# A change to a kernel

A Trainium2 kernel in raw Bass. Each change is traced through the code before it is run; then its result is given, and at the end why.

## The inputs

From the reference program:

~~~python
D_MODEL = 1024
BATCH = 1
SEQ = 512
DEPTH = 4
N_MIXERS = 3
EPS = 1e-6
N_POOL_LAYERS = (DEPTH + 2) // 3
N_GDN_LAYERS = (DEPTH + 1) // 3
N_MLA_LAYERS = DEPTH // 3
POOL_WIDTH = 2 * D_MODEL
POOL_WINDOWS = (2, 4, 8, 16)
POOL_GROUP = POOL_WIDTH // len(POOL_WINDOWS)
GDN_HEADS = 8
GDN_DK = 128
GDN_DV = 256
GDN_CONV = 4
GDN_CHUNK = 64
GDN_QK = GDN_HEADS * GDN_DK
GDN_V = GDN_HEADS * GDN_DV
GDN_CONV_CH = 2 * GDN_QK + GDN_V
GDN_IN = 2 * GDN_QK + 2 * GDN_V + 2 * GDN_HEADS
MLA_HEADS = 16
MLA_NOPE = 128
MLA_ROPE = 64
MLA_V = 128
MLA_Q_LORA = 768
MLA_KV_LORA = 512
MLA_QK = MLA_NOPE + MLA_ROPE
MLA_WIDTH = MLA_HEADS * MLA_V
MLA_IN = MLA_Q_LORA + MLA_KV_LORA + MLA_ROPE + MLA_WIDTH
ROPE_THETA = 10000.0
Q_BLOCK = 128
DEPTH_2 = 2
CHUNK = 64
QBLOCK = 128
MAX_STREAM_OFFSET = 4096
D_SSD = D_MODEL
SSD_HEADDIM = 64
SSD_HEADS = D_SSD // SSD_HEADDIM
SSD_GROUPS = 4
D_STATE = 128
SSD_CONV = 4
SSD_CHUNK = CHUNK
D_CONV = D_MODEL
CONF_KERNEL = 31
DIFF_HEADS = 8
def setup_inputs(seed=0):
    out = dict(first_inputs(seed))
    for name, value in second_inputs(seed + 1).items():
        if name != "x":
            out[name + "_2"] = value
    return out
def setup_inputs(seed=0):
    import zlib
    import numpy as np
    out = dict(_drawn_inputs(seed))
    spreads = {}
    factors = {'pool_scale': 3.197,
     'gdn_norm_g': 4.18,
     'mla_q_norm_g': 8.0,
     'mla_kv_norm_g': 8.0,
     'a_conv_b_2': 2.768,
     'a_d_skip_2': 2.899,
     'a_dw_b_2': 5.383,
     'a_ln_w_2': 4.267,
     'a_ln_b_2': 8.0,
     'c_q_norm_w_2': 5.064,
     'c_k_norm_w_2': 4.475,
     'c_lq1_2': 4.045,
     'c_lk1_2': 7.879,
     'c_lk2_2': 8.0,
     'c_subln_w_2': 3.91}
    for name, (base, spread) in spreads.items():
        noise = np.random.default_rng([zlib.crc32(name.encode()), seed]).standard_normal(out[name].shape)
        drawn = base * np.exp(spread * noise) if base else spread * noise
        out[name] = __import__('jax').numpy.asarray(drawn.astype(out[name].dtype))
    for name, factor in factors.items():
        out[name] = (out[name] * factor).astype(out[name].dtype)
    return out
~~~

## The kernel

This version passes the check below. Parts that the changes do not touch are left out, as marked.

~~~python
import math
from contextlib import ExitStack
import numpy as np
SEQ, D = 512, 1024
P = 128
KD = D // P
EPS = 1e-6
RING = 4
# ... lines 9 to 14 stand in the diff
NCH = SEQ // P
NEG = -3.0e37
NEG_RAW = -1.0e30
ROUND = 1.5 * 2.0 ** 23
# ... lines 19 to 64 left out
        pos, before = s["slot"][j]
# ... lines 66 to 70 left out
        b, before, _ = s["tile"][j][m]
# ... lines 72 to 74 left out
        _, _, through = s["tile"][j][m]
# ... lines 76 to 80 left out
        self.at_start, self.after = [], {x: [] for x in flat}
# ... lines 82 to 111 left out
def program(nc, T, out, counts, layers):
# ... lines 113 to 127 left out
        SECTIONS += [(f"{name}{n}", iters, items) for name, iters, items in SLOTS.get(kind, [])]
    W = Stream(SECTIONS)
    top = ExitStack()
    with top:
# ... lines 132 to 137 stand in the diff
            return [Steps(sem(f"{section}_{e}"), counts.setdefault((section, e), {})) for e in engines]
        xT = sb("xT", [P, KD, SEQ])
        xh = sb("xh", [P, KD, SEQ], F32R)
        xl = sb("xl", [P, KD, SEQ], F32R)
# ... lines 142 to 152 left out
        psum = top.enter_context(nc.psum_tensor("psum", [P, 8, SEQ], F32))
# ... lines 154 to 392 left out
                if ss:
                    out["steps"][e] = ss
            return out
        def pool_layer(n, l):
# ... lines 397 to 410 stand in the diff
            tables_in = sem(f"pool_tables_in{n}")
            ae, ve = steps(f"pool{n}", "scalar", "vector")
            def out_at(g, m):
                return (secs[g + 1], 0, (10 if g < 3 else 0) + m // 2, m % 2)
# ... lines 415 to 423 left out
            def scalar(act):
                for g in range(4):
# ... lines 426 to 428 left out
                    for m in range(G):
# ... lines 430 to 437 left out
            def tensor(pe):
                def out_products(g):
                    for m in range(KD):
                        product(pe, *out_at(g, m), yh[:, g % 2], yl[:, g % 2],
                                [ve.at(f"y lo {k}", g) for k in range(G)])
                        if g == 3:
                            behind("tensor", pe, n, m)
                for g in range(4):
# ... lines 446 to 450 left out
                    for m in range(G):
                        product(pe, secs[g], 0, 8 + m // 2, m % 2, ph, pl, [ve.at(f"p lo {k}", g) for k in range(G)])
# ... lines 453 to 455 left out
            def vector(dve):
# ... lines 457 to 469 left out
                def pooled(g, pair):
# ... lines 471 to 487 left out
                    for m in pair:
                        dve.wait_ge(*ve.at(f"p {m}", g))
                        dve.tensor_copy(ph[:, m, :], u[:, m, :]).then_inc(*ve.done(f"p hi {m}"))
                    for m in pair:
                        dve.wait_ge(*ve.at(f"p hi {m}", g))
                        dve.tensor_tensor(pl[:, m, :], u[:, m, :], ph[:, m, :].bitcast(F32), ALU.subtract)\
                           .then_inc(*ve.done(f"p lo {m}"))
                def gated(g, m):
# ... lines 496 to 498 left out
                    dve.scalar_tensor_tensor(out=u[:, m, :], in0=tile(at[0], at[2], at[3]),
                                             scalar=scale[:, g * G + m:g * G + m + 1], in1=gate[:, m, :],
                                             op0=ALU.mult, op1=ALU.mult).then_inc(*taken(at[0], at[2], at[3]))
                    dve.wait_ge(*tile_taken(*at))
                    dve.tensor_copy(yh[:, g % 2, m, :], u[:, m, :]).then_inc(*ve.done(f"y hi {m}"))
                    dve.wait_ge(*ve.at(f"y hi {m}", g))
                    dve.tensor_tensor(yl[:, g % 2, m, :], u[:, m, :], yh[:, g % 2, m, :].bitcast(F32), ALU.subtract)\
# ... lines 506 to 511 left out
                for g in range(4):
                    ve.turn()
                    for m in range(G):
# ... lines 515 to 518 left out
                    for m in range(1, G):
                        take_gate(g, m)
                    for m in range(G):
# ... lines 522 to 539 left out
                          .then_inc(out_stored, 16)
                sp.wait_ge(out_stored, 16 * 2 * NCH)
            return {"sync": sync}
        def even_layer(n, l):
# ... lines 544 to 549 stand in the diff
            ue = sb("e_ue", [P, 2, PADU + SEQ])
            xds = sb("e_xd", [P, 2, NCH, 2 * P])
            xd, xw = xds[:, 0, :, :], xds[:, 1, :, :]
# ... lines 553 to 563 stand in the diff
            expa = sb("e_expa", [P, H])
# ... lines 565 to 585 stand in the diff
            sums = gp[:, 0, :, :]
            pair = [stg[:, 0, 0:2, :], stg[:, 1, 0:2, :], gp[:, 1, :, :]]
            g1, g2 = param("final_g"), param("a_norm_w")
            dtb, alog = param("a_dt_bias"), param("a_a_log")
# ... lines 590 to 609 left out
                return tile(S, j, m)
            def chunks(ap):
                return ap.rearrange("p (c n) -> p c n", c=NCH)
            def heads(ap):
# ... lines 614 to 620 stand in the diff
                dve.wait_ge(*ae.of(f"raw hi {k}"))
                dve.scalar_tensor_tensor(out=rawl[k], in0=xT[:, k, :], scalar=gains[:, k:k + 1],
                                         in1=rawh[k].bitcast(F32), op0=ALU.mult, op1=ALU.subtract)\
                   .then_inc(*ve.done(f"raw lo {k}"))
# ... lines 625 to 638 left out
            def tail_scalar(act, m):
# ... lines 640 to 642 left out
                if m < KD - 1:
                    act.activation(pair[m % 3][:, 0, :], xT[:, m, :], ACT.Square, scale=math.sqrt(EPS))\
# ... lines 645 to 649 left out
                act.activation(rawh[m], xT[:, m, :], ACT.Copy, scale=gains[:, m:m + 1]).then_inc(*ae.done(f"raw hi {m}"))
# ... lines 651 to 659 left out
            def raw_tensor(pe):
                ready = [ve.of(f"raw lo {k}") for k in range(KD)]
                for k in range(KD):
                    for j in range(2):
                        product(pe, S, 0, glu_at(0, j), 0, rawh, rawl, ready, k, k + 1)
# ... lines 665 to 680 left out
            def norms_vector(dve):
# ... lines 682 to 692 left out
                dve.memset(pick[:, :].bitcast(F32), 0.0).then_inc(*ve.done("pick 0"))
                dve.memset(Q[:, :].bitcast(F32), 0.0).then_inc(*ve.done("rows 0"))
                dve.wait_ge(*ve.of("rows 0"))
                dve.tensor_copy(pick[0:16, :], ident[0:16, 0:H]).then_inc(*ve.done("pick hi"))
                dve.tensor_copy(pick[32:48, :], ident[0:16, 0:H]).then_inc(*ve.done("pick lo"))
# ... lines 698 to 729 left out
            def tap(dve, c, k):
# ... lines 731 to 741 left out
                else:
                    dve.wait_ge(*ve.of(f"tap {c} {k - 1 if odd else k - 2}"))
                    out, old = here, here
                    if k >= (EARLY - 1 if odd else TAPS - 1):
                        out = conv31[:, c, :]
                    if odd and k >= EARLY:
                        old = conv31[:, c, :]
# ... lines 749 to 755 left out
            def glu_vector(dve, t, other):
# ... lines 757 to 768 left out
                dve.tensor_tensor(conv31[:, a, :], conv31[:, a, :], wbank(1), ALU.add).then_inc(*ve.done(f"conv {a}"))
# ... lines 770 to 784 left out
            def gate_scalar(act, t):
                for x in range(2):
# ... lines 787 to 789 left out
                    act.activation(zs[:, 2 * t + x, :], bank(j), ACT.Silu).then_inc(*taken(S, j, 0))
            def dt_vector(dve):
                z, e, u, r, q, is0 = (dts[:, a, :] for a in range(6))
                dve.wait_ge(*te.of("z tokens"))
                dve.tensor_tensor(heads(z), heads(wbank(3)[:, 0:64]), dtb.unsqueeze(1).to_broadcast([P, NCH, H]), ALU.add)\
# ... lines 795 to 829 left out
                dve.scalar_tensor_tensor(out=heads(u), in0=gcol[:, 0, :, :], scalar=-1.0,
                                         in1=expa[:, :].unsqueeze(1).to_broadcast([P, NCH, H]), op0=ALU.mult,
# ... lines 832 to 848 left out
                dve.tensor_copy(Q[0:16, :], wbank(3)[0:16, :]).then_inc(*ve.done("rows hi"))
                dve.wait_ge(*ve.of("rows hi"))
                dve.tensor_tensor(Q[32:48, :], wbank(3)[0:16, :], Q[0:16, :].bitcast(F32), ALU.subtract)\
                   .then_inc(*ve.done("rows"))
            def dt_scalar(act, part):
                z, e, u, r, q, is0 = (dts[:, a, :] for a in range(6))
                if part == 0:
                    act.wait_ge(*done(DT))
                    act.activation(zrow[:, :], bank(DT)[0:16, :], ACT.Copy).then_inc(*taken(S, DT, 0))
# ... lines 858 to 872 left out
            def dt_tokens(pe):
                pe.wait_ge(*ae.of("ln first"))
                pe.wait_ge(*free(DT))
                for c in range(NCH):
                    last = pe.transpose(wbank(3)[:, c * H:(c + 1) * H], zrow[:, c * P:(c + 1) * P], ident[0:16, 0:16])
# ... lines 878 to 916 left out
            def work_tensor(pe, i, more, early=None):
# ... lines 918 to 940 left out
                for c in range(3):
# ... lines 942 to 947 left out
                    pe.matmul(wbank(2 + c % 2)[:, 0:2 * P], btok[:, c, :], xw[:, c, :], start=True, stop=True)\
# ... lines 949 to 953 left out
                for h in range(HG):
# ... lines 955 to 958 left out
                    pe.matmul(wbank(h % 2), pick[:, 4 * i + h:4 * i + h + 1].to_broadcast([48, P]), Q[:, :],
# ... lines 960 to 982 left out
            def work_scalar(act, i, between):
                act.wait_ge(*te.of(f"{i} B tokens"))
                act.activation(btok[:, :, :], chunks(wbank(2)), ACT.Copy).then_inc(*ae.done(f"{i} B tokens"))
# ... lines 986 to 1073 left out
            def ln_mean(pe):
                pe.wait_ge(*ae.of(f"{GROUPS - 2} ln y"))
                pe.wait_ge(*ve.of(f"tap 7 {TAPS - 1}"))
                for k in range(KD):
                    last = pe.matmul(wbank(0), ones, conv31[:, k, :], start=k == 0, stop=k == KD - 1)
# ... lines 1079 to 1084 left out
            def ln_scalar(act, part):
# ... lines 1086 to 1088 left out
                if part == 1:
                    for k in range(KD):
# ... lines 1091 to 1093 left out
                        act.activation(sq[:, k % 2, :], conv31[:, k, :], ACT.Square).then_inc(*ae.done(f"square {k}"))
# ... lines 1095 to 1098 left out
            def ln_silu(act, k):
                act.wait_ge(*ve.of(f"normed {k}"))
                act.activation(conv31[:, k, :], conv31[:, k, :], ACT.Silu, scale=lnw[:, k:k + 1], bias=lnb[:, k:k + 1])\
                   .then_inc(*ae.done(f"silu {k}"))
            def yb_rows(k):
                return (xh[:, k, :], xl[:, k, :]) if k < 6 else (yh[:, k - 4, :], yl[:, k - 4, :])
            def ln_hi(act, k):
                act.wait_ge(*ve.of(f"y {k}"))
                act.wait_ge(*done(in_at(3, 5) if k < 6 else OUTA + 7))
                act.activation(yb_rows(k)[0], conv31[:, k, :], ACT.Copy).then_inc(*ae.done(f"yb hi {k}"))
            def ln_centered(dve, k):
                dve.wait_ge(*ae.of("mean"))
                dve.tensor_tensor(conv31[:, k, :], conv31[:, k, :], R[:, :], ALU.subtract)\
                   .then_inc(*ve.done(f"centered {k}"))
            def ln_normed(dve, k):
                dve.wait_ge(*ae.of("1/std"))
                dve.tensor_tensor(conv31[:, k, :], conv31[:, k, :], R[:, :], ALU.mult).then_inc(*ve.done(f"normed {k}"))
            def ln_y(dve, k):
                dve.wait_ge(*ae.of(f"silu {k}"))
                dve.wait_ge(*free(glu_at(k // 2, 4 + k % 2)))
                dve.tensor_tensor(conv31[:, k, :], conv31[:, k, :], zs[:, k, :], ALU.mult).then_inc(*ve.done(f"y {k}"))
            def ln_lo(dve, k):
                dve.wait_ge(*ae.of(f"yb hi {k}"))
                dve.tensor_tensor(yb_rows(k)[1], conv31[:, k, :], yb_rows(k)[0].bitcast(F32), ALU.subtract)\
                   .then_inc(*ve.done(f"yb lo {k}"))
            def tensor(pe):
# ... lines 1125 to 1148 left out
                def end_pieces():
                    hi = [yh[:, k, :] for k in range(4)] + y_rows(2)[0]
                    lo = [yl[:, k, :] for k in range(4)] + y_rows(2)[1]
# ... lines 1152 to 1303 left out
            tails[n] = {"scalar": tail_scalar, "vector": tail_vector}
            x_ready.append([tile_taken(*out3_at(m)) for m in range(KD)])
            return {"sync": sync, "gpsimd": gpsimd, "scalar": scalar, "tensor": tensor, "vector": vector}
        def gdn_layer(n, l):
# ... lines 1308 to 1313 stand in the diff
            qv = sb("g_qv", [P, 3, SEQ])
            kdec = sb("kdec", [P, NCH, P])
            kkc = sb("kkc", [P, NCH, P])
            vb = sb("vb", [P, NCH, DV])
            d1 = sb("d1", [P, NCH, P])
            d2 = sb("d2", [P, NCH, P])
            eg = sb("eg", [P, SEQ])
            N = sb("N", [P, NCH, P])
            A = sb("A", [P, NCH, P])
# ... lines 1323 to 1330 stand in the diff
            gcol = sb("gcol", [P, 4, NCH, H])
            egl = sb("egl", [P, NCH, H])
            gts = sb("g_ts", [P, 8, NCH * H])
            expa = sb("g_expa", [P, H])
# ... lines 1335 to 1354 left out
            halves = {i: [(h, x) for h, x in GDN_OUTS.get(i, [])] for i in range(H)}
            def in_at(i, x):
                return at["V0 V1".split()[x - V0] if x >= V0 else "K" if x == K else "Q", i]
# ... lines 1358 to 1363 left out
            def y_operand(h):
                return yh[:, h % 3], yl[:, h % 3], [ve.of(f"{h} y lo {d}") for d in range(2)]
# ... lines 1366 to 1381 left out
            def gate_vector(dve):
# ... lines 1383 to 1387 left out
                dve.tensor_tensor(zrow[:, :], bank(BA)[0:16, :], R[0:16, :], ALU.mult).then_inc(*taken(S, BA, 0))
                dve.memset(pre[:, :, 0:3], 0.0).then_inc(*ve.done("pads"))
                dve.memset(pick[:, :].bitcast(F32), 0.0).then_inc(*ve.done("pick 0"))
                dve.memset(Ghl[:, :].bitcast(F32), 0.0).then_inc(*ve.done("rows 0"))
                dve.wait_ge(*ve.of("rows 0"))
                dve.tensor_copy(pick[0:8, :], ident[0:8, 0:H]).then_inc(*ve.done("pick hi"))
                dve.tensor_copy(pick[32:40, :], ident[0:8, 0:H]).then_inc(*ve.done("pick lo"))
                dve.wait_ge(*te.of("z tokens"))
                dve.tensor_tensor(heads(z), zt[:, :, 8:16], dtb.unsqueeze(1).to_broadcast([P, NCH, H]), ALU.add)\
# ... lines 1397 to 1424 left out
                dve.scalar_tensor_tensor(out=heads(u), in0=heads(t), scalar=-1.0,
                                         in1=expa[:, :].unsqueeze(1).to_broadcast([P, NCH, H]), op0=ALU.mult,
                                         op1=ALU.mult).then_inc(*ve.done("g"))
                yield
                dve.wait_ge(*te.of("G"))
                dve.tensor_copy(gcol[:, 1, :, :], heads(wbank(0)[:, 64:96])).then_inc(*ve.done("G"))
                dve.wait_ge(*ve.of("G"))
                dve.tensor_tensor(r, wbank(0)[:, 96:128], gcol[:, 1, :, :].rearrange("p c h -> p (c h)"), ALU.subtract)\
                   .then_inc(*ve.done("last-G"))
                yield
                dve.wait_ge(*te.of("G rows"))
# ... lines 1436 to 1439 left out
                dve.wait_ge(*ae.of("exp G"))
                dve.tensor_scalar(gcol[:, 2, :, :], heads(e), -1.0, None, ALU.mult).then_inc(*ve.done("-exp G"))
                yield
            def gate_scalar(act):
# ... lines 1444 to 1457 left out
                act.wait_ge(*ve.of("last-G"))
                act.activation(egl[:, :, :], heads(wbank(0)[:, 96:128]), ACT.Exp).then_inc(*ae.done("exp last"))
                act.activation(e, gcol[:, 1, :, :].rearrange("p c h -> p (c h)"), ACT.Exp).then_inc(*ae.done("exp G"))
                act.activation(gcol[:, 3, :, :].rearrange("p c h -> p (c h)"), r, ACT.Exp)\
                   .then_inc(*ae.done("exp last-G"))
# ... lines 1463 to 1467 left out
            def z_tokens(pe):
                pe.wait_ge(*free(BA))
                for c in range(NCH):
                    last = pe.transpose(wbank(0)[:, c * 16:(c + 1) * 16], zrow[:, c * P:(c + 1) * P], ident[0:16, 0:16])
                last.then_inc(*te.done("z tokens"))
            def g_sums(pe):
# ... lines 1474 to 1477 left out
                pe.matmul(wbank(0)[:, 96:128], ones, gts[:, 2, :], start=True, stop=True).then_inc(*te.done("G"))
            def g_rows(pe):
                pe.wait_ge(*ve.of("last-G"))
# ... lines 1481 to 1483 left out
                last.then_inc(*te.done("G rows"))
# ... lines 1485 to 1508 left out
            def behind_vector(dve, i):
                yield from take_and_taps(dve, V0, i)
                yield from take_and_taps(dve, V1, i)
                if i < H - 1:
# ... lines 1513 to 1527 left out
            def q_square(act, i):
# ... lines 1529 to 1531 left out
                act.activation(qsq, stream(QQ, i), ACT.Square, scale=math.sqrt(DV * 128 * EPS))\
                   .then_inc(*ae.done(f"{i} q square"))
            def work_tensor(pe, i, more):
# ... lines 1535 to 1561 left out
                pe.matmul(wbank(3), pick[:, i:i + 1].to_broadcast([40, P]), Ghl[:, :], start=True, stop=True)\
                  .then_inc(*te.done(f"{i} G row"))
# ... lines 1564 to 1571 left out
                pe.wait_ge(*ae.of(f"{i} exp G row"))
# ... lines 1573 to 1595 left out
                for s in range(3):
                    pe.wait_ge(*ve.of(f"{i} U8" if s == 0 else f"{i} U join {s - 1}"))
                    if s < 2:
                        four(0, N, U, f"join {s}")
                        four_transposes(2, U, f"U transposed {s}")
                    else:
                        quarters(0, N[HI, :, LO], U[HI, :, HI], "join 2")
                        quarters(2, U[LO, :, LO], None, "U transposed 2")
                    more(f"join {s}")
# ... lines 1605 to 1617 left out
                pe.wait_ge(*ve.of(f"{i} U join 2"))
                for c in range(NCH):
                    if c:
# ... lines 1621 to 1623 left out
                        if c == 1:
                            pe.wait_ge(*ve.of(f"{i} q exp G"))
# ... lines 1626 to 1646 left out
            def work_scalar(act, i):
                hi = [in_at(i, V1)]
                if i < H - 1:
# ... lines 1650 to 1652 left out
                if i < H - 1:
# ... lines 1654 to 1663 left out
                act.activation(eg[:, :], wbank(3), ACT.Exp).then_inc(*ae.done(f"{i} exp G row"))
# ... lines 1665 to 1690 left out
                if i < H - 1:
# ... lines 1692 to 1700 left out
                if i < H - 1:
# ... lines 1702 to 1708 left out
            def work_vector(dve, i, fill, y_before):
                beta, G, mexp, dec = (gcol[:, q, :, i] for q in range(4))
                dve.wait_ge(*te.of(f"{i} G row"))
                dve.tensor_tensor(d1[:, :, :], chunks(wbank(3)), spread(G), ALU.subtract).then_inc(*ve.done(f"{i} d"))
# ... lines 1713 to 1727 left out
                if i == 0:
                    dve.wait_ge(*ae.of("exp last-G"))
# ... lines 1730 to 1732 left out
                dve.tensor_tensor(cS, cE, mexp, ALU.mult).then_inc(*ve.done(f"{i} -beta exp G/ss"))
# ... lines 1734 to 1754 left out
                dve.wait_ge(*ae.of(f"{i} exp G row"))
                dve.tensor_tensor(eg[:, :], stream(QQ, i), eg[:, :], ALU.mult).then_inc(*ve.done(f"{i} q exp G"))
# ... lines 1757 to 1771 left out
                for s in range(3):
                    dve.wait_ge(*te.of(f"{i} join {s}"))
# ... lines 1774 to 1782 left out
                    dve.wait_ge(*ve.of(f"{i} U8" if s == 0 else f"{i} U join {s - 1}"))
                    if s < 2:
                        dve.tensor_tensor(U[:, :, :], U[:, :, :], chunks(wbank(1)), ALU.add)\
                           .then_inc(*ve.done(f"{i} U join {s}"))
                    else:
                        dve.tensor_copy(U[LO, :, HI], quarter(1)).then_inc(*ve.done(f"{i} U join 2"))
                    fill(f"U join {s}")
# ... lines 1790 to 1828 left out
            def y_vector(dve, i, part):
# ... lines 1830 to 1834 left out
                else:
                    d = part - 2
                    dve.wait_ge(*ve.of(f"{i} y {d}"))
                    dve.tensor_copy(yh[:, i % 3, d, :], yf[:, d, :]).then_inc(*ve.done(f"{i} y hi {d}"))
                    dve.wait_ge(*ve.of(f"{i} y hi {d}"))
                    dve.tensor_tensor(yl[:, i % 3, d, :], yf[:, d, :], yh[:, i % 3, d, :].bitcast(F32), ALU.subtract)\
                       .then_inc(*ve.done(f"{i} y lo {d}"))
            SITES = ["kk", "N transposed", "N2", "U2", "N4", "U4", "N8", "U8", "join 0", "joined 0", "join 1", "joined 1",
                     "join 2", "joined 2", "v new 0", "o 0", "kS 1", "v new 1", "o 1", "kS 2", "v new 2", "o 2", "kS 3",
                     "v new 3", "o 3"]
            PIECES = {i: [7] + [2] * 13 + [2, 1] * 5 + [5] for i in (1, 2, 3, 4, H - 1)}
            PIECES[0] = [7] + [2] * 13 + [1] * 10 + [4]
            PIECES_BETWEEN = [7] + [2] * 23 + [5]
            TAKES = {0: {"N2": 1, "U2": 1, "U4": 2, "U8": 2, "Y 0": 2, "U join 0": 2, "Y 1": 1, "U join 1": 1, "Y 2": 1,
                         "U join 2": 1, "v new 0": 1, "state 0": 1, "rhs 1": 1, "v new 1": 1, "state 1": 1,
                         "rhs 2": 1, "v new 2": 1, "v new 3": 1},
                     H - 1: {"N2": 1, "U2": 2, "U4": 2, "U8": 2, "Y 0": 2, "U join 0": 1, "Y 1": 1, "U join 1": 1,
                             "U join 2": 1, "v new 0": 1, "state 0": 1, "rhs 1": 1, "v new 1": 1, "state 1": 1,
                             "rhs 2": 1, "v new 2": 1, "state 2": 1, "rhs 3": 1, "v new 3": 2, "o summed": 2}}
            TAKES_BETWEEN = {"N2": 1, "U2": 1, "U4": 2, "U8": 2, "Y 0": 2, "U join 0": 2, "Y 1": 1, "U join 1": 1,
                             "Y 2": 1, "U join 2": 1, "v new 0": 1, "state 0": 1, "rhs 1": 2, "v new 1": 1,
                             "state 1": 2, "rhs 2": 1, "v new 2": 1, "state 2": 1, "rhs 3": 1, "v new 3": 2,
                             "o summed": 2}
            def tensor(pe):
# ... lines 1859 to 1868 left out
                def pieces(i):
                    tiles = [in_at(i, V1)]
                    if i < H - 1:
# ... lines 1872 to 1882 left out
                    if i < H - 1:
# ... lines 1884 to 1886 left out
                for i in range(H):
                    rest = pieces(i)
                    counts_of = dict(zip(SITES, PIECES.get(i, PIECES_BETWEEN)))
# ... lines 1890 to 1895 left out
                hi, lo, ready = ([t for h in (H - 2, H - 1) for t in (y_operand(h)[a] if a == 2 else
# ... lines 1897 to 1903 left out
            def scalar(act):
                gate_scalar(act)
                for i in range(H):
# ... lines 1907 to 1911 left out
            def vector(dve):
# ... lines 1913 to 1925 left out
                for i in range(H):
# ... lines 1927 to 1934 left out
                for part in range(4):
                    y_vector(dve, H - 1, part)
# ... lines 1937 to 1950 left out
        def rotary_tables(dve, act, st, sa, which, pos_i, cosT, sinT, tmp, inv, engine):
            a, k, m = tmp
            if engine == "vector":
# ... lines 1954 to 1957 left out
                dve.tensor_scalar(k, a, 1.0 / (2 * math.pi), ROUND, ALU.mult, ALU.add).then_inc(*st.done("turns a"))
# ... lines 1959 to 1970 left out
                act.wait_ge(*sa.at("|r|"))
                act.activation(cosT, m, ACT.Sin, scale=-1.0, bias=bias[:, 2:3]).then_inc(*sa.done("cos"))
        def mla_layer(n, l):
            S = f"mla{n}"
# ... lines 1975 to 1984 stand in the diff
            xrot = sb("mla_xrot", [P, SEQ])
            mk = sb("mk", [P, P])
            maskb = sb("maskb", [P, 2, P], BF16)
            identb, causal = maskb[:, 0, :], maskb[:, 1, :]
# ... lines 1989 to 1994 left out
            qn, kn, gs, vt, qr = part(0, 2), part(2, 2), part(4, 2), part(6, 4), one(10)
            prob = work[:, 12 * SEQ:17 * SEQ].rearrange("p (h n) -> p h n", h=2)
            pT = work[:, 17 * SEQ:17 * SEQ + 1280]
            c = [one(t if t < CKV else 10 + t - CKV) for t in range(CKV + CQ)]
# ... lines 1999 to 2006 stand in the diff
            ab, tb, vbs = steps(f"mla_c{n}", "scalar", "tensor", "vector")
            ae, te, ve = steps(S, "scalar", "tensor", "vector")
            x_ready_before = x_ready[-1][-1]
            off_q = [sum(range(t + 1)) * P for t in range(NCH)]
            off_k = [sum(NCH - u for u in range(t)) * P for t in range(NCH)]
            FRONT, BEHIND = MLA_FRONT, MLA_BEHIND
            IN0 = CKV + 1 + CQ
            first, k_at, v_at, q_at, g_at, out_at = [], [IN0], {0: IN0 + 1}, [IN0 + 5], [IN0 + 3], {}
            j = IN0 + 8
            for i in range(PAIRS):
# ... lines 2017 to 2023 left out
                if i < PAIRS - 1:
# ... lines 2025 to 2030 left out
                if i < PAIRS - 1:
# ... lines 2032 to 2040 left out
            def c_slot(t):
                return t if t < CKV else t + 1
# ... lines 2043 to 2045 left out
            def operand(dve, t):
                q = t >= CKV
                hi, lo = (qh[:, t - CKV, :], ql[:, t - CKV, :]) if q else (kh[:, t, :], kl[:, t, :])
                g = gq[:, t - CKV:t - CKV + 1] if q else gkv[:, t:t + 1]
# ... lines 2050 to 2055 left out
            def c_vector(dve):
# ... lines 2057 to 2065 left out
                dve.wait_ge(*tile_done(S, 0, CKV, 0))
                dve.tensor_tensor(krx, tile(S, CKV, 0), R[:, :], ALU.mult).then_inc(*taken(S, CKV, 0))
                c_take(dve, 4)
                dve.wait_ge(*free(CKV))
# ... lines 2070 to 2078 left out
                for t in range(CKV):
# ... lines 2080 to 2082 left out
                for t in range(CKV, CQ + CKV):
# ... lines 2084 to 2092 left out
            def c_factor(act, q):
                t = CKV + CQ - 1 if q else CKV - 1
                act.wait_ge(*tb.at(f"sum {t}"))
                act.activation(Rt[:, :], wbank(int(q)), ACT.Ln, scale=1.0 / ((CQ if q else CKV) * P), bias=bias[:, 0:1])\
# ... lines 2097 to 2103 left out
            def c_scalar(act):
# ... lines 2105 to 2110 left out
                used(act, CKV)
                act.wait_ge(*free(CKV))
                rotate(act, krx)
                used(act, CKV + 1)
                c_factor(act, False)
                c_square(act, 4)
                for t in range(5, CKV + CQ):
# ... lines 2118 to 2130 left out
            def c_sum(pe, t):
                q = t >= CKV
                pe.wait_ge(*ab.at(f"square {t}"))
                pe.matmul(wbank(int(q)), ones, sq[:, t % 2, :], start=t in (0, CKV), stop=t in (CKV - 1, CKV + CQ - 1))\
                  .then_inc(*tb.done(f"sum {t}"))
            def c_tensor(pe):
                nv["first product"](pe, S, 0, 0)
                for j in range(1, CKV + 1 + CQ):
# ... lines 2139 to 2141 left out
                for x, _ in enumerate(k_pieces(pe, 0, [vbs.at(f"c lo {k}") for k in range(CKV)])):
                    if x == 1:
                        c_sum(pe, CKV + CQ - 1)
# ... lines 2145 to 2148 left out
                for _ in q_pieces(pe, 0, [vbs.at(f"c lo {CKV + k}") for k in range(CQ)]):
                    pass
            def k_pieces(pe, i, waits=None):
                for m in range(2):
                    for k in (0, 2):
                        product(pe, S, 0, k_at[i], m, kh, kl, waits, k, k + 2)
                        yield
            def q_pieces(pe, i, waits=None):
                for x in range(3):
                    for k in (0, 2, 4):
                        product(pe, S, 0, q_at[i] + x, 0, qh, ql, waits, k, k + 2)
# ... lines 2160 to 2165 left out
            def v_pieces(pe, i):
                for half in range(2):
                    j = v_at[i] + half
                    q = W.pos(S, j)
                    for t in range(NCH):
# ... lines 2171 to 2175 left out
                        for k in range(2):
                            kk, s, w = 2 * half + k, slice(t * P, (t + 1) * P), slice(k * 4 * P, (k + 1) * 4 * P)
                            pe.matmul(gbank(b), kh[:, kk, s], whi[:, q, w], start=kk == 0, stop=False)
                            pe.matmul(gbank(b), kl[:, kk, s], whi[:, q, w], start=False, stop=False)
                            done = pe.matmul(gbank(b), kh[:, kk, s], wlo[:, q, w], start=False, stop=kk == CKV - 1)
# ... lines 2181 to 2185 left out
            def out_pieces(pe, h):
                for m in range(KD):
                    product(pe, S, 0, out_at[h] + m // 4, m % 4, [yh[:, h % 3, d, :] for d in range(2)],
                            [yl[:, h % 3, d, :] for d in range(2)], [ve.of(f"{h} y lo {d}") for d in range(2)])
                    yield
            def end_pieces(pe):
                hi, lo = ([t[:, h % 3, d, :] for h in (PAIRS - 2, PAIRS - 1) for d in range(2)] for t in (yh, yl))
                ready = [ve.of(f"{h} y lo {d}") for h in (PAIRS - 2, PAIRS - 1) for d in range(2)]
# ... lines 2194 to 2196 left out
            def pieces(pe, i):
# ... lines 2198 to 2201 left out
                if i < PAIRS - 1:
# ... lines 2203 to 2206 left out
                if i < PAIRS - 1:
# ... lines 2208 to 2250 left out
            def work_tensor(pe, i):
                rest = pieces(pe, i)
                last_turn = i == PAIRS - 1
# ... lines 2254 to 2311 left out
            def work_scalar(act, i):
# ... lines 2313 to 2325 left out
                if i < PAIRS - 1:
# ... lines 2327 to 2331 left out
                if i < PAIRS - 1:
# ... lines 2333 to 2335 left out
            def work_vector(dve, i):
                last_turn = i == PAIRS - 1
# ... lines 2338 to 2362 left out
                def split_y(hd):
                    dve.wait_ge(*ve.of(f"{i} y {hd}"))
                    dve.tensor_copy(yh[:, i % 3, hd, :], prob[:, hd, 0:SEQ]).then_inc(*ve.done(f"{i} y hi {hd}"))
                    dve.wait_ge(*ve.of(f"{i} y hi {hd}"))
                    dve.tensor_tensor(yl[:, i % 3, hd, :], prob[:, hd, 0:SEQ], yh[:, i % 3, hd, :].bitcast(F32),
# ... lines 2368 to 2397 left out
            def tensor(pe):
                c_tensor(pe)
                for i in range(PAIRS):
# ... lines 2401 to 2403 left out
            def scalar(act):
                c_scalar(act)
                for i in range(PAIRS):
# ... lines 2407 to 2411 left out
            def vector(dve):
                c_vector(dve)
                for i in range(PAIRS):
# ... lines 2415 to 2429 left out
            nv["then"].append(tables)
            return merge(nv, me)
        def odd_layer(n, l):
            S = f"odd{n}"
# ... lines 2434 to 2439 stand in the diff
            rot, halves = mk[:, 0, :], mk[:, 2, :]
            turned = sb("o_turned", [P, 2, P])
            maskb = sb("o_maskb", [P, 2, P], BF16)
            identb, allowed = maskb[:, 0, :], maskb[:, 1, :]
# ... lines 2444 to 2453 left out
            vT = sb("o_vT", [P, 2, SEQ])
            vt = sb("o_vt", [P, NCH, 2 * P])
            gs = sb("o_gs", [P, 2, SEQ])
            prob = sb("o_prob", [P, 2, 1280])
# ... lines 2458 to 2465 stand in the diff
            wq, wk, subln = param("c_q_norm_w"), param("c_k_norm_w"), param("c_subln_w")
            lams = param("c_lams")
            ab, tb, vbs = steps(f"odd_tables{n}", "scalar", "tensor", "vector")
            ae, te, ve = steps(S, "scalar", "tensor", "vector")
# ... lines 2470 to 2479 left out
            def gate_at(i, d):
                return turn_at(i) + (2 if i < PAIRS - 1 else 0) + d
            def out_at(i, m):
                return S, 0, (32 + 2 * i if i < PAIRS - 1 else 38) + m // 4, m % 4
# ... lines 2484 to 2593 left out
            def pieces(pe, i):
                for j in range(turn_at(i), turn_at(i) + (8 if i < PAIRS - 1 else 2)):
# ... lines 2596 to 2598 left out
                if i == PAIRS - 1:
                    for h in range(PAIRS - 1):
# ... lines 2601 to 2603 left out
            def out_product(pe, h, m):
                product(pe, *out_at(h, m), [yh[:, h, d, :] for d in range(2)], [yl[:, h, d, :] for d in range(2)],
                        [ve.of(f"{h} y lo {d}") for d in range(2)])
            def takes(dve, i):
                if i < PAIRS - 1:
# ... lines 2609 to 2614 left out
                if i < PAIRS - 1:
# ... lines 2616 to 2621 left out
                else:
                    for h in range(PAIRS - 1):
# ... lines 2624 to 2626 left out
            def token_product(pe, h, t):
                S_, _, j, _ = out_at(PAIRS - 1, 4 * h)
# ... lines 2629 to 2632 left out
                for d in range(2):
                    pe.wait_ge(*ve.of(f"{PAIRS - 1} y lo {d}"))
                    ycols, wcols = slice(t * P, (t + 1) * P), slice(d * 4 * P, (d + 1) * 4 * P)
                    pe.matmul(gbank(bk), yh[:, PAIRS - 1, d, ycols], whi[:, q, wcols], start=d == 0, stop=False)
                    pe.matmul(gbank(bk), yl[:, PAIRS - 1, d, ycols], whi[:, q, wcols], start=False, stop=False)
                    last = pe.matmul(gbank(bk), yh[:, PAIRS - 1, d, ycols], wlo[:, q, wcols], start=False, stop=d == 1)
                last.then_inc(*((slot_used[q], 1) if t == NCH - 1 else (tile_ready, 1)))
            def x_to_tokens(pe, k):
                h = k // 4
                pe.wait_ge(*tile_taken(*out_at(PAIRS - 2, k)))
# ... lines 2643 to 2651 left out
            def work_tensor(pe, i):
                rest = pieces(pe, i)
                last_turn = i == PAIRS - 1
# ... lines 2655 to 2746 left out
            def work_scalar(act, i):
                last_turn = i == PAIRS - 1
# ... lines 2749 to 2806 left out
            def work_vector(dve, i):
                last_turn = i == PAIRS - 1
# ... lines 2809 to 2849 left out
                def split_y(hd):
                    dve.wait_ge(*ve.of(f"{i} y gated {hd}"))
                    dve.tensor_copy(yh[:, i, hd, :], gs[:, hd, :]).then_inc(*ve.done(f"{i} y hi {hd}"))
                    dve.wait_ge(*ve.of(f"{i} y hi {hd}"))
                    dve.tensor_tensor(yl[:, i, hd, :], gs[:, hd, :], yh[:, i, hd, :].bitcast(F32), ALU.subtract)\
# ... lines 2855 to 2915 left out
            def tensor(pe):
# ... lines 2917 to 2933 left out
                for i in range(PAIRS):
# ... lines 2935 to 2940 left out
            def scalar(act):
# ... lines 2942 to 2956 left out
                for i in range(PAIRS):
# ... lines 2958 to 2960 left out
            def vector(dve):
# ... lines 2962 to 2979 left out
                for i in range(PAIRS):
                    work_vector(dve, i)
                for m in range(KD):
                    dve.wait_ge(*ae.of(f"x rows {m // 4} {m % 4}"))
                    add_tile(dve, *out_at(PAIRS - 1, m), m)
# ... lines 2985 to 2992 left out
            x_ready.append([tile_taken(*out_at(PAIRS - 1, m)) for m in range(KD)])
# ... lines 2994 to 3002 left out
        for n, (kind, j) in enumerate(plan):
            with ExitStack() as mine:
                area[0] = mine
                stages.append(STAGE[kind](n, j))
            area[0] = top
# ... lines 3008 to 3011 left out
        block = top.enter_context(nc.Block())
# ... lines 3013 to 3067 left out
def gdn_order():
    order = [("ba",), ("K", 0), ("Q", 0), ("V0", 0)]
    for i in range(8):
        order += [("V1", i)] + ([("K", i + 1), ("Q", i + 1)] if i < 7 else []) + [("z", i, 0), ("z", i, 1)]
# ... lines 3072 to 3082 left out
def tiles(w, n=P):
    for c in range(0, w.shape[1], n):
        yield w[:, c:c + n]
def slot_sources(kind, l, A):
# ... lines 3087 to 3095 left out
    if kind == "gdn":
# ... lines 3097 to 3099 left out
        for name, *which in gdn_order():
# ... lines 3101 to 3103 left out
            elif name in ("K", "Q"):
# ... lines 3105 to 3167 left out
    if kind == "odd":
# ... lines 3169 to 3172 left out
        K, Q, V, GATE = 1024, 0, 2048, 3072
        yield from heads(0, K, Q, V)
        for t in range(3):
            yield from heads(t + 1, K)
            yield from heads(t, GATE)
            yield from heads(t + 1, Q, V)
# ... lines 3179 to 3181 left out
def lay_out_weights(layers, A):
    seen, slots = {}, []
    for kind in layers:
# ... lines 3185 to 3188 left out
        for (nk, nm, *_), w in zip(shapes, parts):
            assert w.shape == (nk * P, nm * P), (kind, w.shape, nk, nm)
# ... lines 3191 to 3194 left out
def columns(v):
    v = np.asarray(v, np.float32)
    lead = int(np.prod(v.shape[:-1]))
    return v.reshape(lead, -1, P).transpose(2, 0, 1).reshape(P, -1)
# ... lines 3199 to 3236 left out
def lay_out_parameters(A):
    at, parts = 0, small_parameters(A)
    for name, v in parts.items():
        PARAMS[name] = (at, at + v.shape[1])
        at += v.shape[1]
# ... lines 3242 to 3244 left out
BIASES = (EPS, EPS * 128, math.pi / 2, 1e-5, EPS * EPS, 128 * EPS * EPS, 64 * EPS)
GDN_MASKS = ("upper", "-strict lower", "blocks 16", "join 16", "join 32", "join 64")
def constants():
# ... lines 3248 to 3250 left out
    for s in (16, 32, 64):
        c[f"join {s}"] = (p // (2 * s) == x // (2 * s)) & (p // s % 2 == 0) & (x // s % 2 == 1)
# ... lines 3253 to 3266 left out
def kernel(**inputs):
# ... lines 3268 to 3274 left out
    for _ in range(2):
        nc = bacc.Bacc("TRN2", target_bir_lowering=False, num_devices=1,
                       dynamic_dma_scratch_size=DMA_SCRATCH)
        T = {name: nc.dram_tensor(f"{name}_dram", a.shape, mybir.dt.from_np(a.dtype), kind="ExternalInput").ap()
# ... lines 3279 to 3283 left out
~~~

## The check

Each version is built for the chip and then run in the instruction-level simulator with its race detector on. The run must end, and the outputs must be finite and agree with the reference within bounds. A version can fail by a data race, a semaphore race, a deadlock, NaN or inf, wrong values, a read of memory that it has not written, or a refusal by the build. The simulator fills memory that was never written with NaN and refuses most reads of bytes that still belong to an earlier tile.

## Change 1, to the kernel above

~~~diff
--- before.py
+++ after.py
@@ -9,6 +9,7 @@
 BANKS = 4
 SLOT = 1024
 DMA_SCRATCH = 1024
+ROW, HOME = 512, 128
 LO_PIECE = 256
 WINDOWS = (2, 4, 8, 16)
 PAD = max(WINDOWS)
@@ -132,6 +133,12 @@
         area = [top]
         def sb(name, shape, dt=F32):
             return area[0].enter_context(nc.sbuf_tensor(name, shape, dt))
+        def halves_at(name, shape, apart=0, dt=F32R):
+            n, lead = math.prod(shape[1:]), (HOME + apart) % ROW // 4
+            t = area[0].enter_context(nc.sbuf_tensor(name, [P, lead + 2 * n], dt, align_bytes=ROW))
+            axes = " ".join("abc"[:len(shape) - 1])
+            return [t[:, lead + x * n:lead + (x + 1) * n].rearrange(f"p ({axes}) -> p {axes}",
+                                                                    **dict(zip("abc", shape[1:]))) for x in range(2)]
         def sem(name):
             return top.enter_context(nc.semaphore(name))
         def steps(section, *engines):
@@ -397,14 +404,12 @@
             nv = norm(n, param(f"norm_g{(0, 3)[l]}"), l == 1)
             G = D * 2 // 4 // P
             secs = [f"pool_g{g}_{n}" for g in range(5)]
+            ph, pl = halves_at(f"pool_p{n}", [P, G, SEQ])
             u = sb(f"pool_u{n}", [P, G, SEQ])
             cum = sb(f"pool_cum{n}", [P, 2, PAD + SEQ])
             d = sb(f"pool_d{n}", [P, 2, SEQ])
-            ph = sb(f"pool_ph{n}", [P, G, SEQ], F32R)
-            pl = sb(f"pool_pl{n}", [P, G, SEQ], F32R)
-            yh = sb(f"pool_yh{n}", [P, 2, G, SEQ], F32R)
-            yl = sb(f"pool_yl{n}", [P, 2, G, SEQ], F32R)
             gate = sb(f"pool_g{n}", [P, G, SEQ])
+            yh, yl = halves_at(f"pool_y{n}", [P, 2, G, SEQ])
             head = sb(f"pool_head{n}", [P, 4, PAD])
             onesrow = sb(f"pool_onesrow{n}", [P, SEQ])
             scale = param(f"pool_scale{l}")
@@ -544,6 +549,7 @@
             S = f"even{n}"
             GROUPS, HG, H, TAPS, EARLY = 4, 4, 16, 31, 13
             PADU = TAPS - 1
+            yh, yl = halves_at("e_y", [P, 4, SEQ])
             stg = sb("e_stg", [P, 2, 4, SEQ])
             gp = sb("e_gp", [P, 2, 2, SEQ])
             gains = sb("e_gains", [P, KD])
@@ -553,11 +559,7 @@
             btok = sb("e_btok", [P, NCH, P])
             cbm = sb("e_cbm", [P, NCH, P])
             HS = sb("e_HS", [P, 3, 2 * P])
-            yh = sb("e_yh", [P, 4, SEQ], F32R)
-            yl = sb("e_yl", [P, 4, SEQ], F32R)
-            Q = sb("e_Q", [48, SEQ], F32R)
-            pick = sb("e_pick", [48, H], F32R)
-            zrow = sb("e_zrow", [16, SEQ])
+            zrow = btok[:, :, :].rearrange("p c n -> p (c n)")[0:16, :]
             gcol = sb("e_gcol", [P, 3, NCH, H])
             ecl = sb("e_ecl", [P, H, NCH])
             dts = sb("e_dts", [P, 6, NCH * H])
@@ -565,21 +567,21 @@
             mU = sb("e_mU", [P, P])
             ecs = sb("e_ecs", [P, 2, SEQ])
             Dd = sb("e_D", [P, 2, SEQ])
+            Q = sb("e_Q", [48, SEQ], F32R)
+            pick = sb("e_pick", [48, H], F32R)
             whole = area[0]
             with ExitStack() as until_first_taken:
                 area[0] = until_first_taken
-                rawh, rawl = ([t[:, k, :] for k in range(KD)]
-                              for t in (sb(name, [P, KD, SEQ], F32R) for name in ("e_rawh", "e_rawl")))
+                rawh, rawl = ([t[:, k, :] for k in range(KD)] for t in halves_at("e_raw", [P, KD, SEQ]))
             area[0] = whole
-            conv31 = sb("e_c", [P, KD, SEQ])
-            zs = sb("e_zs", [P, KD, SEQ])
+            conv31, zs = halves_at("e_c", [P, KD, SEQ], dt=F32)
             hn = [stg[:, k // 2, 2 + k % 2, :] for k in range(4)] + [ecs[:, k, :] for k in range(2)] + \
                 [Dd[:, k, :] for k in range(2)]
             with ExitStack() as until_taps_end:
                 area[0] = until_taps_end
                 uk = sb("e_uk", [P, GROUPS, PADU + SEQ])
             area[0] = whole
-            y2 = sb("e_y2", [P, 4, SEQ], F32R)
+            y2 = halves_at("e_y2", [P, 2, SEQ])
             flat = xds[:, :, :, :].rearrange("p a c v -> p (a c v)")
             yf = flat[:, 0:2 * SEQ].rearrange("p (d s) -> p d s", d=2)
             sg = flat[:, 0:2 * SEQ].rearrange("p (d s) -> p d s", d=2)
@@ -614,7 +616,7 @@
                 return ap.rearrange("p (c h) -> p c h", c=NCH)
             def y_rows(i):
                 if i == 2:
-                    return [y2[:, d, :] for d in range(2)], [y2[:, 2 + d, :] for d in range(2)]
+                    return [y2[0][:, d, :] for d in range(2)], [y2[1][:, d, :] for d in range(2)]
                 a = 2 * (i % 2) if i < 2 else 0
                 return [yh[:, a + d, :] for d in range(2)], [yl[:, a + d, :] for d in range(2)]
             def raw_lo(dve, k):
@@ -1308,6 +1310,7 @@
             S = f"gdn{n}"
             nv = norm(n, param("norm_g1"), True)
             H, DV, BA = 8, 256, 0
+            yh, yl = halves_at("gy", [P, 3, 2, SEQ])
             pre = sb("pre", [P, 4, 3 + SEQ])
             gs = sb("gs", [P, 2, SEQ])
             kb = sb("g_k", [P, 2, SEQ])
@@ -1323,8 +1326,6 @@
             U = sb("U", [P, NCH, P])
             NA = sb("NA", [P, 2, NCH, P])
             NB = sb("NB", [P, 2, NCH, P])
-            yh = sb("gyh", [P, 3, 2, SEQ], F32R)
-            yl = sb("gyl", [P, 3, 2, SEQ], F32R)
             Ghl = sb("Ghl", [40, SEQ], F32R)
             pick = sb("g_pick", [40, H], F32R)
             zrow = sb("g_zrow", [16, SEQ])
@@ -1975,10 +1976,9 @@
             nv = norm(n, param("norm_g2"), True)
             PAIRS, CQ, CKV = 8, 6, 4
             SCALE = 192 ** -0.5
-            qh = sb("cqh", [P, CQ, SEQ], F32R)
-            ql = sb("cql", [P, CQ, SEQ], F32R)
-            kh = sb("ckvh", [P, CKV, SEQ], F32R)
-            kl = sb("ckvl", [P, CKV, SEQ], F32R)
+            qh, ql = halves_at("cq", [P, CQ, SEQ])
+            kh, kl = halves_at("ckv", [P, CKV, SEQ])
+            yh, yl = halves_at("my", [P, 3, 2, SEQ])
             cosT = sb("cosT", [P, SEQ])
             sinT = sb("sinT", [P, SEQ])
             kr = sb("kr", [P, SEQ])
@@ -1999,8 +1999,6 @@
             pos_i = one(6).bitcast(I32)
             tmp = [one(7), one(8), one(9)]
             rc, krx = [one(16), one(17)], one(18)
-            yh = sb("myh", [P, 3, 2, SEQ], F32R)
-            yl = sb("myl", [P, 3, 2, SEQ], F32R)
             xr, xt = sq[:, 0, :], sq[:, 1, :]
             pos_in, rotated = sem("mla_pos_in"), sem("mla_rotated")
             gq, gkv = param("mla_q_norm_g"), param("mla_kv_norm_g")
@@ -2434,6 +2432,7 @@
             nv = norm(n, param("c_norm_w"), True)
             PAIRS = 4
             LAM0 = 0.8 - 0.6 * math.exp(-0.3 * 1)
+            yh, yl = halves_at("o_y", [P, PAIRS, 2, SEQ])
             cosT = sb("o_cosT", [P, SEQ])
             sinT = sb("o_sinT", [P, SEQ])
             mk = sb("o_mk", [P, 3, P])
@@ -2458,8 +2457,6 @@
             p1 = sb("o_p1", [P, 2, SEQ])
             pT = sb("o_pT", [P, 2, 1280])
             ot = sb("o_ot", [P, 2, NCH, P])
-            yh = sb("o_yh", [P, PAIRS, 2, SEQ], F32R)
-            yl = sb("o_yl", [P, PAIRS, 2, SEQ], F32R)
             pos_i = pT[:, 0, 0:SEQ].bitcast(I32)
             tmp = [prob[:, 0, 0:SEQ], prob[:, 0, SEQ:2 * SEQ], prob[:, 1, 0:SEQ]]
             pos_in = sem("odd_pos_in")
~~~

### Trace

1. Hunks in order.
 - Constants `ROW, HOME = 512, 128`.
 - New `halves_at`: one `sbuf_tensor` with `align_bytes=ROW`, a lead of 32 elements, and two equal views.
 - Pool: `ph, pl` go first, and `yh, yl` go after `gate`.
 - Even: `yh, yl` go first, `zrow` becomes a view of `btok`, and `Q`, `pick` go after `Dd`. `rawh/rawl`, `conv31/zs` and `y2` become halves.
 - `y_rows(2)` indexes `y2[0]` and `y2[1]`.
 - Gdn: `gy` goes first.
 - Mla: `cq`, `ckv` and `my` become halves at the front.
 - Odd: `o_y` goes first.
 - No semaphore, wait, instruction or PSUM bank changes.

2. Shapes in `halves_at`. `(HOME + apart) % ROW // 4` groups left to right: 128 % 512 = 128, and 128 // 4 = 32 elements. For `[P, 2, 4, 512]`, n = 4096 and the tensor is `[P, 32 + 8192]`. The views are columns 32..4128 and 4128..8224, so the last one ends exactly at the tensor's end. `axes` is "a b c" and the sizes come from `shape[1:]`. For `[P, KD, SEQ]` it is "a b". Each view keeps its whole partition dim and a contiguous run, so operands stay legal for TensorE, ScalarE and VectorE. The 32 lead elements are in neither view, so they are never read. `conv31, zs` pass `dt=F32`, as before, and the others stay F32R.

3. `y2` was `[P, 4, SEQ]` with hi at 0..1 and lo at 2..3. It is now two `[P, 2, SEQ]` views, and `y2[0][:, d, :]`, `y2[1][:, d, :]` match. The shape is right at the printed use.

4. `zrow` on `btok`: could `btok` be overwritten while the transposes still read `zrow`? ACT writes `zrow` in `dt_scalar` part 0. PE reads it in `dt_tokens`: `pe.transpose(wbank(3)[:, c * H:(c + 1) * H], zrow[:, c * P:(c + 1) * P], ...)`, c = 0..3. The printed `btok` write is `act.wait_ge(*te.of(f"{i} B tokens"))` followed by the copy into `btok[:, :, :]`. The gates computed from "z tokens" feed `Q`, the group rows and `xw`, so `dt_tokens` belongs before the groups' work. The Trainium skill's TensorE page says matmuls start and complete in program order, so "0 B tokens" on `te` then implies that the four transposes are done. The exact call site is in left-out lines. The view is 512 columns (4 * 128) by 16 partitions from 0, the old shape. All of `btok` is rewritten before group 0 reads it, so no stale rows are read. This closes on the data order.

5. Pool into even is the sharpest place: layers share addresses. The tail's ACT writes `pair[m % 3]` and `rawh[m]` for early m while PE still reads pool `yh[:, 1]`, `yl[:, 1]` for later m. Bytes are counted from the common 512-aligned start of the layer area, taking no allocation by `norm`, whose body is left out.
 Pool: ph 128-8320, pl to 16512, u to 24704, cum (2*528*4 = 4224) to 28928, d to 33024, gate to 41216. The next boundary is 41472, plus 128 gives yh 41600-57984 and yl 57984-74368. Half 1 is 49792-57984 and 66176-74368. head ends at 74624 and onesrow at 76672.
 Even: yh/yl 128-16512, stg to 32896, gp to 41088, gains to 41120, ue (4336) to 45456, xds to 53664, btok to 55712, cbm to 57760, HS to 60832, gcol 61600, ecl 61856, dts 63392, expa 63456, mU 63968, ecs 68064, Dd 72160, Q 74208, pick 74272. Boundary 74752, plus 128: rawh 74880-91264, rawl to 107648.

6. Does raw hit `yl[:, 1]`? 74880 is above 74368, so no. It does overlap onesrow (74624-76672). onesrow is an input of pooling. `rawh[0]` needs the final x tile 0, which needs an output product of g = 3. That product waits for all four `ve.at(f"y lo {k}", g)`, which follow the pooled operands. This closes by dataflow.

7. Does `pair` hit something live? stg 16512-32896 lies on u, cum and d, and gp 32896-41088 lies on d's end and gate. The last reads of u and gate are `gated` and the `yl` subtraction, both before "y lo". Every g = 3 product waits for "y lo", and the square of tile m waits for that product's x. Middle trip m = 3: product 4 may be running, but it reads only 49792-57984 and 66176-74368. Last trip m = 7: all products are done. gains (41088-41120) lies on gate's last tile. Its writer is left out.

8. `Q` (72160-74208) and `pick` (74208-74272) lie inside the live `yl[:, 1]`. Could `dve.memset(Q...)` come too early? Old layout: pool yl was 49280-65664, with half 1 from 57472. Old Q was 60704-62752 and old pick ended at 62816, both inside it. The memsets therefore already had to follow pool's last output product. The moved buffers need the same wait, and no instruction moved.

9. `hn` uses ecs and Dd, now 63968-72160, partly on `yl[:, 1]`. Formerly they lay at 68000-76192, above yl. Were `hn[5..7]` written per tile before R exists, that would race. Its writers are left out; the name and the two-norm structure (`sums`, `pair`) suggest a value scaled by the norm, which needs every x tile. Left as residual risk.

10. `conv31/zs` land exactly where raw stood (74880-107648), the same overlay as before. uk runs from 107648 to 116320. y2 aligns to 108032 plus 128 and ends at 116352. It overlays uk only, after `until_taps_end`, as its predecessor did.

11. Mla into pool. cq 128-24704, ckv 25216-41600, my 42112-66688, cosT to 68736, sinT to 70784, kr to 72832, xrot to 74880. The late readers are `end_pieces` on my. Pool's early buffers (ph, u, cum, d, gate, all below 41216) miss it. head and onesrow lie on xrot and what follows. Those are consumed by the attention that produces the last y, ahead of the x tiles. Pool's own y is written after products of the new x.

12. Gdn into mla. cq and ckv lie on gy's bytes. A complete c tile needs all eight x tiles, hence all gdn output products. Mla keeps `x_ready_before = x_ready[-1][-1]`, the last x tile, for its early work. Odd's `o_y` is written only after its attention.

13. Space. Even drops zrow (2048). Each other layer grows by leads and alignment gaps of about 0.6 to 1.5 KiB. The total cannot be formed from the printed lines.

14. Forecast: no printed fault. The riskiest new access is `rawh[0]` at 74880, just above the live pool `yl[:, 1]` ending at 74368. The placement of Q, pick before raw makes it clear. The `zrow` alias is closed by TensorE's completion order. The remaining doubt is `hn`, the space total and other left-out cross-layer writes. A pass is expected.

Verdict before the run: it passes the check (chance of passing: 81 in 100).

### Result

The version passed the check. It also gave the right result on a Trainium2 chip.

## Why change 1 passed

A near version failed with a data race:

~~~text
RaceCondition: Single-core race (core 0)
WRITE(e_stg) without proper synchronization with prior op READ(pool_y4) which is PE instruction #7463, but this WRITE is only synchronized with PE instructions through #7450.
Prior Instruction I-20998 :  PE Matmult wait:S[pool4_vector]>=154 out=[dt.float32@psum_set+1536:[[4096, 128], [1, 512]]] in=[dt.float32r@pool_y4_set+2080:[[8224, 128], [1, 512]], dt.float32r@whi_set+1152:[[4096, 128], [1, 128]]] start_tensor_calc=True stop_tensor_calc=False tile_size=(128, 128) tile_position=(0, 0) 
[cut]
~~~

From that version to this one:

~~~diff
--- before.py
+++ after.py
@@ -134,7 +134,7 @@
         def sb(name, shape, dt=F32):
             return area[0].enter_context(nc.sbuf_tensor(name, shape, dt))
-        def halves_at(name, shape, apart=0):
+        def halves_at(name, shape, apart=0, dt=F32R):
             n, lead = math.prod(shape[1:]), (HOME + apart) % ROW // 4
-            t = area[0].enter_context(nc.sbuf_tensor(name, [P, lead + 2 * n], F32R, align_bytes=ROW))
+            t = area[0].enter_context(nc.sbuf_tensor(name, [P, lead + 2 * n], dt, align_bytes=ROW))
             axes = " ".join("abc"[:len(shape) - 1])
             return [t[:, lead + x * n:lead + (x + 1) * n].rearrange(f"p ({axes}) -> p {axes}",
@@ -406,9 +406,9 @@
             secs = [f"pool_g{g}_{n}" for g in range(5)]
             ph, pl = halves_at(f"pool_p{n}", [P, G, SEQ])
-            yh, yl = halves_at(f"pool_y{n}", [P, 2, G, SEQ])
             u = sb(f"pool_u{n}", [P, G, SEQ])
             cum = sb(f"pool_cum{n}", [P, 2, PAD + SEQ])
             d = sb(f"pool_d{n}", [P, 2, SEQ])
             gate = sb(f"pool_g{n}", [P, G, SEQ])
+            yh, yl = halves_at(f"pool_y{n}", [P, 2, G, SEQ])
             head = sb(f"pool_head{n}", [P, 4, PAD])
             onesrow = sb(f"pool_onesrow{n}", [P, SEQ])
@@ -575,6 +575,5 @@
                 rawh, rawl = ([t[:, k, :] for k in range(KD)] for t in halves_at("e_raw", [P, KD, SEQ]))
             area[0] = whole
-            conv31 = sb("e_c", [P, KD, SEQ])
-            zs = sb("e_zs", [P, KD, SEQ])
+            conv31, zs = halves_at("e_c", [P, KD, SEQ], dt=F32)
             hn = [stg[:, k // 2, 2 + k % 2, :] for k in range(4)] + [ecs[:, k, :] for k in range(2)] + \
                 [Dd[:, k, :] for k in range(2)]
~~~

The sharpest place is the hand-over from pool to even. The printed tail line `act.activation(pair[m % 3][:, 0, :], xT[:, m, :], ACT.Square, ...)` fills e_stg while later g = 3 products still read `yh[:, 1]`, `yl[:, 1]`.

Here `yh, yl = halves_at(f"pool_y{n}", ...)` stands after `gate`. On the trace's assumed start, half 1 lies at 49792-57984 and 66176-74368, while stg and gp end at 41088. They fall on u, cum, d and gate, finished before the "y lo" waits. The earlier kernel was protected likewise: stg at 0-16384 and gp at 16384-24576 missed half 1 (from 41088).

The near version put pool_y directly after ph, pl: yh 17024-33408, half 1 from 25216. The message's PE operand `pool_y4_set+2080` is 32 + 2048 elements, so `yh[:, 1, 0, :]`, at 25216-27264. `stg[:, 1, 0:2, :]`, which is `pair[1]`, covers 24704-28800. Likely the write is the m = 1 square; the message names only e_stg. It was ordered only through PE #7450, before read #7463.

The deciding rule, from the message with the Trainium skill's statement that engines are unsynchronized: before an engine overwrites a reused byte that another engine reads, it needs a wait or a barrier covering that byte's last reader.

The trace in hindsight. The forecast was right. Steps 5 and 7 decided it.

Step 12 is false: "cq and ckv lie on gy's bytes". From the same start gy ends at 24704 and ckv begins at 25216, so only cq does. Step 13 is false on step 5's start: "about 0.6 to 1.5 KiB". Gdn and odd add 128 bytes, pool 512, mla 1152.

Steps 4, 8, 9 and 13 rested on left-out lines; steps 11 and 12 also assumed the layer order, and all addresses assumed no `norm` allocation. Step 4 did not test `zrow` (53664-55712, all of btok's columns) against pool half 1; the printed `act.wait_ge(*done(DT))` orders it behind a later product. The simulator pass settles the `hn` and space doubts there; the separate chip run gave the right result.

To carry over. When buffers shared between layers are reordered, compute the byte ranges that the earlier layer's last products still read and compare them with each buffer that the next layer's tail writes per tile.
